# A change to a kernel

A Trainium2 kernel in raw Bass. Each change is traced through the code before it is run; then its result is given, and at the end why.

## The inputs

From the reference program:

~~~python
D_MODEL = 1024
BATCH = 1
SEQ = 512
DEPTH = 2
N_A_LAYERS = DEPTH // 2
N_B_LAYERS = DEPTH - N_A_LAYERS
EPS = 1e-6
NEG_INF = -1e30
ROPE_THETA = 10000.0
GLA_HEADS = 4
GLA_DK = D_MODEL // (2 * GLA_HEADS)
GLA_DV = D_MODEL // GLA_HEADS
GLA_GATE_RANK = 16
GLA_TAU = 16.0
GLA_CHUNK = 64
GLA_IN = 2 * GLA_HEADS * GLA_DK + 2 * GLA_HEADS * GLA_DV + GLA_GATE_RANK
NSA_HEADS = 16
NSA_KV_HEADS = 4
NSA_GROUP = NSA_HEADS // NSA_KV_HEADS
NSA_HEAD_DIM = D_MODEL // NSA_HEADS
CMP_BLOCK = 32
CMP_STRIDE = 16
CMP_HIDDEN = 4 * NSA_HEAD_DIM
SEL_BLOCK = 64
SEL_TOPK = 16
WINDOW = 512
NSA_QCHUNK = 32
NSA_IN = NSA_HEADS * NSA_HEAD_DIM + 3 * NSA_HEADS
NSA_KV_OUT = 6 * NSA_KV_HEADS * NSA_HEAD_DIM
FORCE_SCORE = 1e4
FFN_DIM = 2816
CONV_WIDTH = 3
gather_blocks = jax.vmap(jax.vmap(lambda blocks, ix: blocks[ix]))
DIFF_HEADS = 4
DIFF_HEAD_DIM = 64
DIFF_WIDTH = DIFF_HEADS * 2 * DIFF_HEAD_DIM
SB_HEADS = 8
SB_HEAD_DIM = 64
SB_WIDTH = SB_HEADS * SB_HEAD_DIM
def setup_inputs(seed=0):
    out = dict(first_inputs(seed))
    for name, value in second_inputs(seed + 1).items():
        if name != "x":
            out[name + "_2"] = value
    return out
def setup_inputs(seed=0):
    import zlib
    import numpy as np
    out = dict(_drawn_inputs(seed))
    spreads = {}
    factors = {'gla_norm': 3.294,
     'kv_norm': 7.964,
     'cmp_pe_k': 8.0,
     'cmp_pe_v': 4.544,
     'norm_attn_2': 2.814,
     'b_gate_2': 8.0,
     'diff_subln_2': 4.931,
     'norm_ffn_2': 3.137,
     'norm_final_2': 2.828}
    for name, (base, spread) in spreads.items():
        noise = np.random.default_rng([zlib.crc32(name.encode()), seed]).standard_normal(out[name].shape)
        drawn = base * np.exp(spread * noise) if base else spread * noise
        out[name] = __import__('jax').numpy.asarray(drawn.astype(out[name].dtype))
    for name, factor in factors.items():
        out[name] = (out[name] * factor).astype(out[name].dtype)
    return out
~~~

## The kernel

This version passes the check below. Parts that the changes do not touch are left out, as marked.

~~~python
from contextlib import ExitStack
import numpy as np
import concourse.bass as bass
from concourse import mybir
ALU = mybir.AluOpType
ACT = mybir.ActivationFunctionType
F32 = mybir.dt.float32
F32R = mybir.dt.float32r
BF16 = mybir.dt.bfloat16
U16 = mybir.dt.uint16
AX_X = mybir.AxisListType.X
P = 128
T = 512
D = 1024
KT = D // P
TT = T // P
FFN = 2816
FT = FFN // P
EPS = 1e-6
NEG = -1e30
GLA_HEADS, GLA_DK, GLA_DV, GLA_TAU, GLA_RANK = 4, 128, 256, 16.0, 16
LEVELS = 7
NSA_HEADS, NSA_KV, DH = 16, 4, 64
# ... lines 24 to 30 stand in the diff
RING = 4
UNIT = KT * P
U_GLA = 1 + 4 + 4 + 8 + 8
U_FFN = 2 * FT + FT
U_NSA_KV = 12
# ... lines 36 to 40 left out
START = {}
_u = 0
for _name, _n in (("gla", U_GLA), ("gla_o", U_RES), ("ffn0", U_FFN), ("kv", U_NSA_KV), ("cmp", U_CMP),
# ... lines 44 to 46 left out
    START[_name] = _u
    _u += _n
UNITS = _u
# ... lines 50 to 56 stand in the diff
N_COLS = _c
CONST = {}
# ... lines 59 to 66 left out
def constants():
    out = np.zeros((P, N_CONST), np.float32)
    def put(name, a):
        lo, hi = CONST[name]
        out[:, lo:hi] = np.asarray(a, np.float32).reshape(P, hi - lo)
# ... lines 72 to 77 left out
    half = DH // 2
    rot = np.zeros((P, P))
# ... lines 80 to 104 left out
def build(nc, x_in, weights, params, consts, masks, out, stop=None):
    ctx = ExitStack()
    with ctx:
# ... lines 108 to 110 left out
        def at(name, shape, dt, offset):
            return nc.alloc_sbuf_tensor_at(name, shape, dt, offset=first_byte + 4 * offset)
        def words(n):
            lo = top[0]
            top[0] += -(-n // 8) * 8
            return lo
# ... lines 117 to 119 left out
        o_XH = words(KT * T)
        o_XL = words(KT * T)
        o_ring = words(RING * 2 * UNIT)
        o_const = words(N_CONST)
        o_par = words(N_COLS)
# ... lines 125 to 131 stand in the diff
        assert o_A + 25690 <= SBUF_WORDS, o_A
        X = at("X", [P, KT, T], F32, o_X)
        XH = at("XH", [P, KT, T], F32R, o_XH)
        XL = at("XL", [P, KT, T], F32R, o_XL)
        w_raw = [at(f"w_raw{s}", [P, KT, P], F32, o_ring + 2 * s * UNIT) for s in range(RING)]
        w_lo = [at(f"w_lo{s}", [P, KT, P], F32R, o_ring + 2 * s * UNIT) for s in range(RING)]
        w_hi = [at(f"w_hi{s}", [P, KT, P], F32R, o_ring + (2 * s + 1) * UNIT) for s in range(RING)]
        const_sb = at("const_sb", [P, N_CONST], F32, o_const)
        par_sb = at("par_sb", [P, N_COLS], F32, o_par)
        rstd = at("rstd", [P, T], F32, o_rstd)
        ss = at("ss", [P, T], F32, o_ss)
        sq = at("sq", [P, 2, T], F32, o_sq)
        o_s = [o_small]
        def small(name, shape, dt=F32):
# ... lines 146 to 152 stand in the diff
        ident_bf = small("ident_bf", [P, P], BF16)
        def C(name):
            lo, hi = CONST[name]
            return const_sb[:, lo:hi]
        def PAR(name):
            lo, hi = COLS[name]
            return par_sb[:, lo:hi]
        ident, ones_m, rot_m, cos_t, sin_t = C("ident"), C("ones"), C("rot"), C("cos"), C("sin")
# ... lines 161 to 193 left out
        g_ol = at("g_ol", [P, 8, T], F32R, o_A + 8192)
        g_osq = at("g_osq", [P, 2, T], F32, o_A + 18432)
# ... lines 196 to 227 stand in the diff
        h_dk = at("h_dk", [P, 4, T], F32, o_A + 2048)
        h_dv = at("h_dv", [P, TT, T], F32, o_A + 4096)
# ... lines 230 to 258 left out
        bank = [ctx.enter_context(nc.psum_tensor(f"bank{b}", [P, T], F32)) for b in range(8)]
        s_const = sem("const_in")
# ... lines 261 to 263 left out
        s_hi = sem("w_hi_ready")
        s_w = sem("unit_split")
        s_used = sem("unit_used")
# ... lines 267 to 280 left out
        s_y, s_yt, s_yc, s_out = (sem("out_" + n) for n in ("y_ready", "yT_ready", "y_copied", "stored"))
        gs = {n: sem("gla_" + n) for n in (
# ... lines 283 to 290 stand in the diff
            "ml")}
        block = ctx.enter_context(nc.Block())
# ... lines 293 to 308 left out
        def _(sp):
# ... lines 310 to 315 left out
            if used_units:
# ... lines 317 to 323 left out
                for u in range(rounds * RING, used_units):
                    sp.wait_ge(s_used, u - RING + 1)
                    sp.dma_start(w_raw[u % RING][:, :, :], weights[u]).then_inc(s_raw[u % RING], 16)
            for c in range(TT):
                sp.wait_ge(s_yc, 2 * c + 2)
                sp.dma_start(out[0, c * P:(c + 1) * P, :], y_tok[:, c, :]).then_inc(s_out, 16)
# ... lines 330 to 338 stand in the diff
            if used_units:
                rounds = used_units // RING
# ... lines 341 to 346 left out
        def _(pe):
# ... lines 348 to 451 left out
                            nc.tensor.matmul(bank[4 + c][:, :], g_a[:, c * P:(c + 1) * P], PAR("w_alpha"),
                                             start=True, stop=True).then_inc(gs["apre"], 1)
# ... lines 454 to 508 left out
            def nsa():
# ... lines 510 to 525 left out
                for t in range(U_NSA_KV):
                    if t >= 4:
                        pe.wait_ge(ns["evac"], t - 3)
# ... lines 529 to 533 left out
                aux(U_NSA_KV - 1)
# ... lines 535 to 652 stand in the diff
                e0 = U_HYB * ly
                def aux(t):
                    if t < 8:
                        pe.wait_ge(hs["evac"], e0 + t + 1)
                        if t or ly:
                            pe.wait_ge(hs["rope"], 8 * ly + t)
                        nc.tensor.matmul(bank[4][:, :], rot_m, h_raw[:, t % 2, :], start=True, stop=True)\
                            .then_inc(hs["rot"], 1)
# ... lines 661 to 816 left out
        def _(act):
            steps = [0]
            def own(ins):
                steps[0] += 1
                ins.then_inc(s_act, 1)
                act.wait_ge(s_act, steps[0])
# ... lines 823 to 905 left out
                def o_hi(f):
                    act.wait_ge(gs["ot"], f + 1)
                    nc.scalar.activation(g_oh[:, f, :], g_o[:, f, :], ACT.Copy).then_inc(gs["oh"], 1)
# ... lines 909 to 921 left out
            def nsa():
# ... lines 923 to 929 left out
                for k in range(KT):
                    nc.scalar.activation(XH2[:, k, :], X[:, k, :], ACT.Copy, scale=gain(KV_MIX_GAIN, k)).then_inc(ns["xh2"], 1)
                for t in range(4):
                    act.wait_ge(ns["evac"], t + 1)
                    if t == 0:
                        act.wait_ge(ns["yl"], 1)
# ... lines 936 to 995 stand in the diff
                    act.wait_ge(hs["vT"], 8 * ly + m + 1)
                    dst, f = (h_dv, m) if m < 4 else (h_sv, m - 4)
                    nc.scalar.activation(dst[:, :, f * P:(f + 1) * P], bank[5][:, :].rearrange("p (c k) -> p c k", c=TT),
                                         ACT.Copy).then_inc(hs["vc"], 1)
# ... lines 1000 to 1012 left out
                units = DIFF_HEADS * TT
# ... lines 1014 to 1118 left out
        def _(dve):
            steps = [0]
            V = nc.vector
            def own(ins):
                steps[0] += 1
                ins.then_inc(s_dve, 1)
                dve.wait_ge(s_dve, steps[0])
# ... lines 1126 to 1187 left out
            def rotate(dst, raw, b, done):
                V.tensor_tensor(n_t1[:, :], raw, cos_t, ALU.mult)
                own(V.tensor_tensor(n_t2[:, :], bank[b][:, :], sin_t, ALU.mult))
                for d, r in dst:
                    ins = V.tensor_tensor(d, n_t1[r, :], n_t2[r, :], ALU.add)
                ins.then_inc(done, 1)
            def gla():
# ... lines 1195 to 1217 left out
                    V.tensor_tensor(dst, b, rstd[:, :], ALU.mult).then_inc(gs["evac"], 1)
# ... lines 1219 to 1273 left out
                for c in range(TT - 1):
                    for h in range(H4):
# ... lines 1276 to 1279 left out
                        else:
                            if h == 0:
                                dve.wait_ge(gs["state"], 4 * c)
                            ins = V.scalar_tensor_tensor(g_state[:, h, :], g_state[:, h, :], g_elast[:, h, c:c + 1], b,
                                                         ALU.mult, ALU.add)
                        ins.then_inc(gs["state"], 1)
                for h in range(H4):
                    dve.wait_ge(gs["ors"], h + 1)
                    for f in (2 * h, 2 * h + 1):
                        lo_ = COLS["gla_norm"][0] + f
# ... lines 1290 to 1293 left out
                    for f in (2 * h, 2 * h + 1):
                        dve.wait_ge(gs["oh"], f + 1)
# ... lines 1296 to 1298 left out
            def nsa():
                dve.wait_ge(s_rstd, 3)
                for k in range(KT):
                    dve.wait_ge(ns["xh2"], k + 1)
# ... lines 1303 to 1314 stand in the diff
                    if 2 <= t <= 5:
                        dve.wait_ge(ns["yh"], t - 1)
                    if t in (8, 9):
                        dve.wait_ge(ns["vT"], t - 7)
                    V.tensor_tensor(raw, bank[t % 4][:, :], rstd[:, :], ALU.mult).then_inc(ns["evac"], 1)
                def lower(t):
                    raw = n_raw[:, t % 2, :]
                    dve.wait_ge(ns["evac"], t + 1)
                    own(V.tensor_copy(n_yt_h[:, :], raw))
                    own(V.tensor_tensor(n_yt_l[:, :], raw, n_yt_h[:, :].bitcast(F32), ALU.subtract))
# ... lines 1325 to 1332 stand in the diff
                    dve.wait_ge(ns["rot"], m + 1)
                    rotate([(n_k[m // 2][d:d + DH, 2 * (m % 2) + e, :], slice(DH * e, DH * e + DH))
                            for e in range(2) for d in (0, DH)], n_raw[:, t % 2, :], 4, ns["rope"])
                for t in range(U_NSA_KV):
                    evac(t)
                    if t < 4:
# ... lines 1339 to 1413 stand in the diff
                n0 = HYB_N[ly]
                u0 = START[f"hyb{ly}"]
# ... lines 1416 to 1418 left out
                lo_ = COLS["subln"][0] + ly
                V.tensor_scalar(h_sub[:, ly:ly + 1], par_sb[:, lo_:lo_ + 1], 1.0 - lam_init, None, ALU.mult)
                dve.wait_ge(s_rstd, n0 + 1)
                def rot(t):
# ... lines 1423 to 1426 left out
                    V.tensor_tensor(dst[:, t % 4, :], h_t1[:, :], h_t2[:, :], ALU.add).then_inc(hs["rope"], 1)
# ... lines 1428 to 1589 left out
def lay_out(a):
# ... lines 1591 to 1598 left out
    qk, kv, r0, a0 = 512, 1024, 2048, 3072
    low = np.concatenate([np.zeros((D, P - GLA_RANK), g.dtype), g[:, a0:]], axis=1)
    units = [_units(low, P), _units(g[:, :a0], a0), _units(a["gla_w_o"][0], D)]
# ... lines 1602 to 1608 stand in the diff
    for ly in range(2):
        units.append(_units(a["w_in_2"][ly], U_HYB * P))
# ... lines 1611 to 1617 left out
    def put(name, x):
        lo, hi = COLS[name]
        params[:, lo:hi] = x.reshape(P, hi - lo)
# ... lines 1621 to 1632 left out
    up[0] = a["gla_b_alpha"][0]
    up[P - GLA_RANK:] = a["gla_w_alpha_up"][0]
# ... lines 1635 to 1641 stand in the diff
    lam = np.zeros((P, 8), np.float32)
    lam[:DH] = a["diff_lambda_2"].transpose(2, 0, 1).reshape(DH, 8)
    put("lam", lam)
    return stream, params
def kernel(**inputs):
# ... lines 1647 to 1654 left out
    args = [nc.dram_tensor(n, v.shape, mybir.dt.from_np(v.dtype), kind="ExternalInput").ap() for n, v in arrays.items()]
    args.append(nc.dram_tensor("out_dram", (1, T, D), F32, kind="ExternalOutput").ap())
# ... lines 1657 to 1659 left out
~~~

## The check

Each version is built for the chip and then run in the instruction-level simulator with its race detector on. The run must end, and the outputs must be finite and agree with the reference within bounds. A version can fail by a data race, a semaphore race, a deadlock, NaN or inf, wrong values, a read of memory that it has not written, or a refusal by the build. The simulator fills memory that was never written with NaN and refuses most reads of bytes that still belong to an earlier tile.

## Change 1, to the kernel above

~~~diff
--- before.py
+++ after.py
@@ -24,7 +24,7 @@
 CMP_BLOCK, CMP_STRIDE, CMP_HIDDEN = 32, 16, 256
 N_CMP = (T - CMP_BLOCK) // CMP_STRIDE + 1
 NC_PAD = 32
-YW = T + CMP_STRIDE
+YW = NSA_KV * T + CMP_STRIDE
 DIFF_HEADS, SB_HEADS = 4, 8
 QSCALE = DH ** -0.5
 SBUF_WORDS = 53200
@@ -50,7 +50,7 @@
 COLS = {}
 _c = 0
 for _name, _n in (("gain", 11 * KT), ("conv_w", 2 * 3 * 2 * FT), ("conv_b", 2 * 2 * FT), ("b_gate", 2 * 16),
-                  ("subln", 2), ("gla_norm", 8), ("w_alpha", 512), ("pe", 2 * 16 * 2), ("w2k", 256),
+                  ("subln", 2), ("gla_norm", 8), ("w_alpha", 512), ("pe", 2 * 16), ("w2k", 256),
                   ("w2v", 128), ("lam", 2 * 4)):
     COLS[_name] = (_c, _c + _n)
     _c += _n
@@ -125,7 +125,7 @@
         o_rstd = words(T)
         o_ss = words(T)
         o_sq = words(2 * T)
-        o_small = words(664)
+        o_small = words(800)
         o_masks = words(MASKS * P // 2)
         o_A = words(0)
         HID = FT * T
@@ -146,7 +146,7 @@
             n = int(np.prod(shape[1:])) * (2 if dt == BF16 else 4) // 4
             t = at(name, shape, dt, o_s[0])
             o_s[0] += (n + 7) // 8 * 8
-            assert o_s[0] <= o_small + 664
+            assert o_s[0] <= o_small + 800
             return t
         masks_bf = at("masks_bf", [P, MASKS, P], BF16, o_masks)
         causal_bf, sb_neg_bf = masks_bf[:, 8, :], masks_bf[:, 9, :]
@@ -196,32 +196,30 @@
         g_ors = at("g_ors", [P, T], F32, o_A + 18432 + 2 * T)
         XH2 = at("XH2", [P, KT, T], F32R, o_A + 14592)
         XL2 = at("XL2", [P, KT, T], F32R, o_A + 14592 + 4096)
-        n_yh = [at(f"n_yh{s}", [P, NSA_KV, YW], F32R, o_A + s * 4 * YW) for s in range(2)]
-        n_yl = [at(f"n_yl{s}", [P, NSA_KV, YW], F32R, o_A + (2 + s) * 4 * YW) for s in range(2)]
+        n_yh = [at(f"n_yh{s}", [P, YW], F32R, o_A + s * YW) for s in range(2)]
+        n_yl = [at(f"n_yl{s}", [P, YW], F32R, o_A + (2 + s) * YW) for s in range(2)]
         n_k = [at(f"n_k{s}", [P, NSA_KV, T], F32, o_A + 8448 + 2048 * s) for s in range(2)]
         n_v = [at(f"n_v{s}", [P, TT, NSA_KV * DH], F32, o_A + 12544 + 1024 * s) for s in range(2)]
         o_N = o_A + 22784
         n_raw = at("n_raw", [P, 2, T], F32, o_N)
-        n_t1 = at("n_t1", [P, T], F32, o_N + 1024)
-        n_t2 = at("n_t2", [P, T], F32, o_N + 1536)
-        n_yt_h = at("n_yt_h", [P, T], F32R, o_N + 1024)
-        n_yt_l = at("n_yt_l", [P, T], F32R, o_N + 1536)
-        n_qraw = at("n_qraw", [P, 8, T], F32, o_XH)
-        n_qrot = at("n_qrot", [P, 8, T], F32, o_XL)
+        n_t1 = at("n_t1", [P, T], F32, o_sq)
+        n_t2 = at("n_t2", [P, T], F32, o_sq + T)
+        n_yt_h = at("n_yt_h", [P, T], F32R, o_sq)
+        n_yt_l = at("n_yt_l", [P, T], F32R, o_sq + T)
+        n_qp = at("n_qp", [P, NSA_HEADS, T], F32, o_XH)
+        n_hT = at("n_hT", [P, 2, CMP_HIDDEN], F32, o_N + 1024)
         n_hid = at("n_hid", [P, 2, 2, P], F32, o_N + 2048)
-        n_kc = small("n_kc", [P, P])
-        n_vc = small("n_vc", [NC_PAD, NSA_KV, DH])
-        n_pe = at("n_pe", [P, 4], F32, o_N + 2560)
-        n_peh = at("n_peh", [P, 2, 16, 2], F32R, o_N + 2568)
-        n_pel = at("n_pel", [P, 2, 16, 2], F32R, o_N + 2632)
-        n_gate = at("n_gate", [P, TT, 48], F32, o_N + 2696)
-        n_PT = at("n_PT", [P, 2, TT, T], F32, o_A)
-        n_P = at("n_P", [P, 2, 2, T], F32, o_A + 4096)
-        n_pc = at("n_pc", [P, NSA_HEADS, TT, NC_PAD], F32, o_A + 6144)
-        n_sc = [at(f"n_sc{s}", [P, T], F32, o_A + 4096 + s * T) for s in range(2)]
+        n_kc = small("n_kc", [P, NSA_KV, 2, NC_PAD])
+        n_bd = at("n_bd", [P, NSA_KV, 2, P], F32, o_N + 1024)
+        n_peh = at("n_peh", [P, 2, 16], F32R, o_N + 2560)
+        n_pel = at("n_pel", [P, 2, 16], F32R, o_N + 2592)
+        n_gate = at("n_gate", [P, TT, 48], F32, o_N + 2624)
+        n_st = at("n_st", [P, 2, P], F32, o_N + 2048)
+        n_PT = at("n_PT", [P, 2, 4, TT, P], F32, o_A)
+        n_P = at("n_P", [P, 4, T], F32, o_A + 4096)
+        n_sc = [at(f"n_sc{s}", [P, T], F32, o_A + 2048 + s * T) for s in range(2)]
+        n_pcT = at("n_pcT", [P, 4, T], F32, o_A + 6144)
         n_cst = small("n_cst", [P, 3, 16])
-        n_pcT = at("n_pcT", [NC_PAD, 2, T], F32, o_N)
-        n_st = at("n_st", [P, 4, P], F32, o_N + 1024)
         n_oh = at("n_oh", [P, 8, T], F32R, o_A + 14592)
         n_ol = at("n_ol", [P, 8, T], F32R, o_A + 14592 + 4096)
         h_dq = at("h_dq", [P, 4, T], F32, o_A)
@@ -283,8 +281,8 @@
             "evac", "vT", "vc", "silu", "apre", "soft", "g", "cum", "b", "D", "E", "Z", "mm", "ev", "qd", "kd", "kdT",
             "kdc", "o", "oc", "st", "state", "osq", "on", "ors", "ot", "oh", "ol")}
         ns = {n: sem("nsa_" + n) for n in (
-            "xh2", "xl2", "evac", "yh", "yl", "rot", "rope", "vT", "vc", "hid", "kvc", "kvcc", "gT", "gate", "cs",
-            "csub", "cmax", "ce", "p", "s", "mx", "exp", "w", "t", "tc", "pT", "pTc", "pv", "oh", "o")}
+            "xh2", "xl2", "evac", "yh", "yl", "rot", "rope", "vT", "vc", "hid", "hT", "hTc", "kvc", "kvcc", "gT",
+            "gate", "p0", "cs", "csub", "cmax", "ce", "p", "s", "mx", "exp", "w", "t", "tc", "pT", "pTc", "pv", "oh", "o")}
         hs = {n: sem("hyb_" + n) for n in (
             "evac", "rot", "rope", "vT", "vc", "gate", "lp", "lsum", "le", "lam", "s", "mx", "exp", "w", "t", "tc", "pv",
             "osq", "on", "ors", "od", "odh", "odl", "z", "ln", "sp", "cum", "a", "spv", "osh", "osl", "mevac", "mt", "m", "mh",
@@ -330,9 +328,11 @@
             sp.wait_ge(s_out, 16 * TT)
         @block.gpsimd
         def _(pool):
+            pool.wait_ge(s_const, 48)
+            ones_unit = ones_m[:, None, :].broadcast_to([P, KT, P])
             def split(s, landed, hi):
                 pool.wait_ge(s_raw[s], landed)
-                nc.gpsimd.tensor_copy(w_hi[s][:, :, :], w_raw[s][:, :, :]).then_inc(s_hi, 1)
+                nc.gpsimd.tensor_tensor(w_hi[s][:, :, :], w_raw[s][:, :, :], ones_unit, ALU.mult).then_inc(s_hi, 1)
                 pool.wait_ge(s_hi, hi)
                 nc.gpsimd.tensor_tensor(w_lo[s][:, :, :], w_raw[s][:, :, :], w_hi[s][:, :, :].bitcast(F32),
                                         ALU.subtract).then_inc(s_w, 1)
@@ -535,118 +535,127 @@
                 pe.wait_ge(ns["yh"], 4)
                 pe.wait_ge(ns["yl"], 4)
                 pe.wait_ge(s_rstd, 3)
-                for i in range(4):
-                    kv, jt = i // 2, i % 2
-                    b = bank[6 + i % 2]
-                    if i >= 2:
-                        pe.wait_ge(ns["hid"], i - 1)
-                    o = b[:, 0:P].rearrange("p (h n) -> p h n", n=NC_PAD)
-                    for half in range(2):
-                        u = START["cmp"] + 2 * i + half
-                        pe.wait_ge(s_w, u + 1)
-                        for r in range(KT):
-                            ip = half * KT + r
-                            blocks = slice(2 * ip, 2 * ip + CMP_STRIDE * (NC_PAD - 1) + 1, CMP_STRIDE)
-                            first, last = ip == 0, ip == 2 * KT - 1
-                            for w, y, e in ((w_hi, n_yh, n_peh), (w_hi, n_yl, n_pel), (w_lo, n_yh, n_peh)):
-                                lhs = w[u % RING][:, r, :]
-                                nc.tensor.matmul(o, lhs, y[kv][:, :, blocks], start=first and w is w_hi and y is n_yh,
-                                                 stop=False, skip_group_check=True)
-                                mm = nc.tensor.matmul(b[:, P:P + 2], lhs, e[:, kv, ip, :], start=False,
-                                                      stop=last and w is w_lo, skip_group_check=True)
-                        mm.then_inc(s_used, 1)
-                pe.wait_ge(ns["hid"], 4)
-                pe.wait_ge(ns["rope"], 4)
-                pe.wait_ge(ns["vc"], 4)
-                for jt in range(2):
-                    mm = nc.tensor.matmul(bank[4][:, 0:P], PAR("w2k")[:, jt * P:(jt + 1) * P], n_hid[:, 0, jt, :],
-                                          start=jt == 0, stop=jt == 1)
-                mm.then_inc(ns["kvc"], 1)
-                for g in range(NSA_KV):
+                for kv in range(2):
+                    o = bank[6 + kv][:, 0:CMP_HIDDEN]
+                    for ip in range(16):
+                        u = START["cmp"] + 4 * kv + ip // 4
+                        i = ip % 4
+                        if i == 0:
+                            pe.wait_ge(s_w, u + 1)
+                        blocks = slice(2 * ip, 2 * ip + CMP_STRIDE * (P - 1) + 1, CMP_STRIDE)
+                        for n, (w, y, e) in enumerate(((w_hi, n_yh, n_peh), (w_hi, n_yl, n_pel), (w_lo, n_yh, n_peh))):
+                            rhs = w[u % RING][:, 2 * i:2 * i + 2, :].rearrange("p a b -> p (a b)")
+                            nc.tensor.matmul(o, y[kv][:, blocks], rhs, start=ip == 0 and n == 0, stop=False)
+                            mm = nc.tensor.matmul(o, e[:, kv, ip:ip + 1].broadcast_to([P, P]), rhs, start=False,
+                                                  stop=ip == 15 and n == 2)
+                        if i == 3:
+                            mm.then_inc(s_used, 1)
+                def hidden_turn(kv):
+                    pe.wait_ge(ns["hid"], kv + 1)
                     for jt in range(2):
-                        mm = nc.tensor.matmul(bank[5][0:NC_PAD, g * DH:(g + 1) * DH],
-                                              n_hid[:, 1, jt, g * NC_PAD:(g + 1) * NC_PAD],
-                                              PAR("w2v")[:, jt * DH:(jt + 1) * DH], start=jt == 0, stop=jt == 1)
-                mm.then_inc(ns["kvc"], 1)
+                        mm = nc.tensor.transpose(bank[4 + kv][:, jt * P:(jt + 1) * P], n_hT[:, kv, jt * P:(jt + 1) * P], ident)
+                    mm.then_inc(ns["hT"], 1)
+                def compressed():
+                    pe.wait_ge(ns["hTc"], 2)
+                    for jt in range(2):
+                        mm = nc.tensor.matmul(bank[6][:, 0:P], PAR("w2k")[:, jt * P:(jt + 1) * P], n_hid[:, 0, jt, :],
+                                              start=jt == 0, stop=jt == 1)
+                    mm.then_inc(ns["kvc"], 1)
+                    for g in range(NSA_KV):
+                        for jt in range(2):
+                            for copy in range(4):
+                                rows = slice(copy * NC_PAD, (copy + 1) * NC_PAD)
+                                mm = nc.tensor.matmul(bank[7][rows, g * DH:(g + 1) * DH],
+                                                      n_hid[:, 1, jt, g * NC_PAD:(g + 1) * NC_PAD],
+                                                      PAR("w2v")[:, jt * DH:(jt + 1) * DH], start=jt == 0, stop=jt == 1)
+                    mm.then_inc(ns["kvc"], 1)
+                def query(e):
+                    raw = n_raw[:, (e + 1) % 2, :]
+                    rd = e // 2
+                    pe.wait_ge(ns["evac"], U_NSA_KV + 1 + e + 1)
+                    if e:
+                        pe.wait_ge(ns["rope"], 4 + e)
+                    nc.tensor.matmul(bank[4][:, :], rot_m, raw, start=True, stop=True).then_inc(ns["rot"], 1)
+                    if e == 0:
+                        pe.wait_ge(ns["kvcc"], 5)
+                    if e % 2 == 0 and rd >= 2:
+                        pe.wait_ge(ns["csub"], rd - 1)
+                    for c in range(TT):
+                        lo_ = c * P + e % 2 * 64
+                        mm = nc.tensor.matmul(bank[6 + rd % 2][:, lo_:lo_ + 64], raw[:, c * P:(c + 1) * P], n_kc[:, rd, :, :],
+                                              start=True, stop=True)
+                    mm.then_inc(ns["cs"], 1)
+                def cmp_turn(rd, b):
+                    pe.wait_ge(ns["p"], rd + 1)
+                    if rd:
+                        pe.wait_ge(ns["pTc"], rd)
+                    for c in range(TT):
+                        mm = nc.tensor.transpose(bank[b][:, c * P:(c + 1) * P], n_sc[rd % 2][:, c * P:(c + 1) * P], ident)
+                    mm.then_inc(ns["pT"], 1)
                 u0 = START["nsa_q"]
                 for t in range(U_NSA_Q):
                     pe.wait_ge(ns["evac"], U_NSA_KV + t - 3)
                     tile(u0 + t, t % 4, XH2, XL2, ns["xl2"] if t == 0 else None)
+                    if t == 0:
+                        pe.wait_ge(ns["rope"], 4)
+                        pe.wait_ge(ns["vc"], 4)
+                        hidden_turn(0)
+                        hidden_turn(1)
                     if t == 1:
+                        compressed()
                         pe.wait_ge(ns["evac"], U_NSA_KV + 1)
-                        pe.wait_ge(ns["kvcc"], 2)
                         turn(5, n_raw[:, 0, :], ns["gT"])
                     if t >= 2:
-                        q_rot(t - 2)
-                q_rot(7)
-                for rd in range(4):
-                    if rd >= 2:
-                        pe.wait_ge(ns["csub"], rd - 1)
-                    r = slice(DH * (rd % 2), DH * (rd % 2) + DH)
-                    for i in range(4):
-                        hq = 8 * (rd // 2) + 2 * i + rd % 2
-                        g = hq // 4
-                        for c in range(TT):
-                            at_ = (i * TT + c) * NC_PAD
-                            mm = nc.tensor.matmul(bank[6 + rd % 2][:, at_:at_ + NC_PAD], n_qraw[r, hq // 2, c * P:(c + 1) * P],
-                                                  n_kc[r, g * NC_PAD:(g + 1) * NC_PAD], start=True, stop=True)
-                    mm.then_inc(ns["cs"], 1)
-                pe.wait_ge(ns["p"], 4)
-                pe.wait_ge(ns["gate"], 1)
+                        query(t - 2)
+                    if t == 5 or t == 7:
+                        pe.wait_ge(ns["gate"], 1)
+                        cmp_turn((t - 5) // 2, 5)
+                query(7)
+                cmp_turn(2, 5)
                 pe.wait_ge(ns["rope"], 12)
-                units = NSA_HEADS * TT
-                for n in range(units + 2):
-                    if n < units:
-                        hq, i = n // TT, n % TT
-                        r = slice(DH * (hq % 2), DH * (hq % 2) + DH)
+                pe.wait_ge(ns["pTc"], 3)
+                pe.wait_ge(ns["csub"], 4)
+                jobs = NSA_HEADS * TT * 2
+                for q in range(jobs + 5):
+                    if q == 4:
+                        cmp_turn(3, 0)
+                    if q < jobs:
+                        e, i, par, c = q // 16, q // 4 % 4, q // 2 % 2, q % 2
                         S = (i + 1) * P
-                        if n >= 2:
-                            pe.wait_ge(ns["exp"], 2 * (n - 1))
-                        for c in range(2):
-                            b = bank[4 + 2 * (n % 2) + c]
-                            nc.tensor.matmul(b[:, 0:S], n_qrot[r, hq // 2, i * P:S], n_k[c][r, hq // 4, 0:S],
-                                             start=True, stop=False)
-                            nc.tensor.matmul(b[:, i * P:S], ident_bf[:, :], causal_bf, start=False, stop=True)\
-                                .then_inc(ns["s"], 1)
-                    if 1 <= n <= units:
-                        m = n - 1
-                        hq, i = m // TT, m % TT
+                        b = bank[4 + q % 4]
+                        if q >= 4:
+                            pe.wait_ge(ns["exp"], q - 3)
+                        nc.tensor.matmul(b[:, 0:S], n_qp[:, 2 * e + par, i * P:S], n_k[c][:, e // 2, 0:S], start=True, stop=False)
+                        nc.tensor.matmul(b[:, i * P:S], ident_bf[:, :], causal_bf, start=False, stop=True)\
+                            .then_inc(ns["s"], 1)
+                    if 3 <= q < jobs + 3:
+                        m = q - 3
+                        i = m // 4 % 4
                         pe.wait_ge(ns["w"], m + 1)
-                        if m:
-                            pe.wait_ge(ns["tc"], 2 * m)
-                        for c in range(2):
-                            for j in range(i + 1):
-                                mm = nc.tensor.transpose(bank[2 + c][:, j * P:(j + 1) * P],
-                                                         n_P[:, m % 2, c, j * P:(j + 1) * P], ident)
-                            mm.then_inc(ns["t"], 1)
-                        if i == 1:
-                            if hq:
-                                pe.wait_ge(ns["pTc"], hq)
-                            for c in range(TT):
-                                mm = nc.tensor.transpose(bank[1][0:NC_PAD, c * P:(c + 1) * P], n_pc[:, hq, c, :], ident)
-                            mm.then_inc(ns["pT"], 1)
-                    if n >= 2 and (n - 2) % TT == TT - 1:
-                        hq = (n - 2) // TT
-                        g = hq // 4
-                        o = bank[0][DH * (hq % 2):DH * (hq % 2) + DH, :]
-                        pe.wait_ge(ns["tc"], 2 * TT * (hq + 1))
-                        pe.wait_ge(ns["pTc"], hq + 1)
-                        if hq % 2 == 0 and hq:
-                            pe.wait_ge(ns["o"], hq // 2)
-                        for c in range(2):
-                            for j in range(TT):
-                                nc.tensor.matmul(o[:, j * P:T], n_v[c][:, j, g * DH:(g + 1) * DH], n_PT[:, c, j, j * P:T],
-                                                 start=c == 0 and j == 0, stop=False)
-                        nc.tensor.matmul(o, n_vc[:, g, :], n_pcT[:, hq % 2, :], start=False, stop=True)\
-                            .then_inc(ns["pv"], 1)
+                        if m >= 3:
+                            pe.wait_ge(ns["tc"], m - 2)
+                        for j in range(i + 1):
+                            mm = nc.tensor.transpose(bank[1 + m % 3][:, j * P:(j + 1) * P], n_P[:, m % 4, j * P:(j + 1) * P], ident)
+                        mm.then_inc(ns["t"], 1)
+                    if q >= 8 and q % 4 == 0:
+                        n = (q - 8) // 4
+                        e, i = n // 4, n % 4
+                        g = e // 2
+                        pe.wait_ge(ns["tc"], 4 * n + 4)
+                        if i == 0:
+                            pe.wait_ge(ns["pTc"], g + 1)
+                            if e:
+                                pe.wait_ge(ns["o"], e)
+                            nc.tensor.matmul(bank[0][:, :], n_bd[:, g, e % 2, :], n_pcT[:, g, :], start=True, stop=False,
+                                             skip_group_check=True)
+                        for j in range(i + 1):
+                            for c in range(2):
+                                for par in range(2):
+                                    mm = nc.tensor.matmul(bank[0][par * DH:(par + 1) * DH, i * P:(i + 1) * P],
+                                                          n_v[c][:, j, g * DH:(g + 1) * DH], n_PT[:, n % 2, 2 * par + c, j, :],
+                                                          start=False, stop=j == i and c == 1, skip_group_check=True)
+                        mm.then_inc(ns["pv"], 1)
                 residual(3, "nsa_o", n_oh, n_ol, ns["o"], 0, 4)
-            def q_rot(e):
-                pe.wait_ge(ns["evac"], U_NSA_KV + 1 + e + 1)
-                if e == 0:
-                    pe.wait_ge(ns["kvcc"], 2)
-                else:
-                    pe.wait_ge(ns["rope"], 4 + e)
-                nc.tensor.matmul(bank[4][:, :], rot_m, n_qraw[:, e, :], start=True, stop=True).then_inc(ns["rot"], 1)
             def hybrid(ly):
                 n0 = HYB_N[ly]
                 u0 = START[f"hyb{ly}"]
@@ -936,60 +945,69 @@
                     for e in range(2):
                         head = 2 * (t % 2) + e
                         r = slice(DH * e, DH * e + DH)
-                        nc.scalar.activation(n_yh[t // 2][0:DH, head, 0:T], n_raw[r, t % 2, :], ACT.Copy)
-                        ins = nc.scalar.activation(n_yh[t // 2][DH:P, head, 0:T - 1], n_raw[r, t % 2, 1:T], ACT.Copy)
+                        nc.scalar.activation(n_yh[t // 2][0:DH, head * T:(head + 1) * T], n_raw[r, t % 2, :], ACT.Copy)
+                        ins = nc.scalar.activation(n_yh[t // 2][DH:P, head * T:(head + 1) * T - 1], n_raw[r, t % 2, 1:T], ACT.Copy)
                     ins.then_inc(ns["yh"], 1)
                 for m in range(4):
                     v_copy(m)
-                for i in range(4):
-                    act.wait_ge(s_used, START["cmp"] + 2 * i + 2)
-                    own(nc.scalar.activation(n_pe[:, i:i + 1], bank[6 + i % 2][:, P:P + 1], ACT.Copy))
-                    nc.scalar.activation(n_hid[:, i // 2, i % 2, :], bank[6 + i % 2][:, 0:P], ACT.Gelu_apprx_tanh,
-                                         bias=n_pe[:, i:i + 1]).then_inc(ns["hid"], 1)
+                for kv in range(2):
+                    act.wait_ge(s_used, START["cmp"] + 4 * kv + 4)
+                    nc.scalar.activation(n_hT[:, kv, :], bank[6 + kv][:, 0:CMP_HIDDEN], ACT.Gelu_apprx_tanh).then_inc(ns["hid"], 1)
+                for kv in range(2):
+                    act.wait_ge(ns["hT"], kv + 1)
+                    nc.scalar.activation(n_hid[:, kv, :, :], bank[4 + kv][:, 0:CMP_HIDDEN].rearrange("p (j n) -> p j n", j=2),
+                                         ACT.Copy).then_inc(ns["hTc"], 1)
                 act.wait_ge(ns["kvc"], 1)
-                nc.scalar.activation(n_kc[:, :], bank[4][:, 0:P], ACT.Copy).then_inc(ns["kvcc"], 1)
+                act.wait_ge(ns["p0"], 1)
+                for par in range(2):
+                    r = slice(par * DH, (par + 1) * DH)
+                    ins = nc.scalar.activation(n_kc[r, :, par, :], bank[6][r, 0:P].rearrange("p (g n) -> p g n", g=NSA_KV), ACT.Copy)
+                ins.then_inc(ns["kvcc"], 1)
                 act.wait_ge(ns["kvc"], 2)
-                nc.scalar.activation(n_vc[:, :, :], bank[5][0:NC_PAD, 0:NSA_KV * DH].rearrange("p (g d) -> p g d", g=NSA_KV),
-                                     ACT.Copy).then_inc(ns["kvcc"], 1)
+                for copy in range(4):
+                    r = slice(copy * NC_PAD, (copy + 1) * NC_PAD)
+                    nc.scalar.activation(n_bd[r, :, copy // 2, copy % 2 * DH:(copy % 2 + 1) * DH],
+                                         bank[7][r, 0:NSA_KV * DH].rearrange("p (g d) -> p g d", g=NSA_KV), ACT.Copy)\
+                        .then_inc(ns["kvcc"], 1)
                 act.wait_ge(ns["gT"], 1)
                 nc.scalar.activation(n_gate[:, :, :], bank[5][:, :].rearrange("p (c k) -> p c k", c=TT)[:, :, 0:48],
                                      ACT.Sigmoid).then_inc(ns["gate"], 1)
                 nc.scalar.preload_act_table_set("natural_log_exp_and_others")
-                for rd in range(4):
+                def cmp_exp(rd):
                     act.wait_ge(ns["cmax"], rd + 1)
                     s = n_sc[rd % 2]
                     nc.scalar.activation(s[:, :], s[:, :], ACT.Exp).then_inc(ns["ce"], 1)
-                units = NSA_HEADS * TT
-                def o_hi(a):
-                    act.wait_ge(ns["pv"], 2 * a + 2)
-                    nc.scalar.activation(n_oh[:, a, :], bank[0][:, :], ACT.Copy).then_inc(ns["oh"], 1)
-                for n in range(units + 4):
-                    if n < units:
-                        S = (n % TT + 1) * P
-                        if n >= 2:
-                            act.wait_ge(ns["tc"], 2 * (n - 1))
-                        for c in range(2):
-                            act.wait_ge(ns["mx"], 2 * n + c + 1)
-                            nc.scalar.activation(n_P[:, n % 2, c, 0:S], bank[4 + 2 * (n % 2) + c][:, 0:S], ACT.Exp,
-                                                 bias=n_st[:, 0, 2 * n + c:2 * n + c + 1],
-                                                 accum_out=n_st[:, 1, 2 * n + c:2 * n + c + 1]).then_inc(ns["exp"], 1)
-                    if 1 <= n <= units:
-                        m = n - 1
-                        hq, i = m // TT, m % TT
-                        if i == 0 and hq:
-                            act.wait_ge(ns["pv"], hq)
-                        for c in range(2):
-                            act.wait_ge(ns["t"], 2 * m + c + 1)
-                            nc.scalar.activation(n_PT[:, c, 0:i + 1, i * P:(i + 1) * P],
-                                                 bank[2 + c][:, 0:(i + 1) * P].rearrange("p (j t) -> p j t", t=P), ACT.Copy)\
-                                .then_inc(ns["tc"], 1)
-                        if i == 2:
-                            act.wait_ge(ns["pT"], hq + 1)
-                            if hq >= 2:
-                                act.wait_ge(ns["pv"], hq - 1)
-                            nc.scalar.activation(n_pcT[:, hq % 2, :], bank[1][0:NC_PAD, :], ACT.Copy).then_inc(ns["pTc"], 1)
-                    if n >= 3 and (n - 3) % (2 * TT) == 2 * TT - 1:
-                        o_hi((n - 3) // (2 * TT))
+                def cmp_copy(rd, b):
+                    act.wait_ge(ns["pT"], rd + 1)
+                    nc.scalar.activation(n_pcT[:, rd, :], bank[b][:, :], ACT.Copy).then_inc(ns["pTc"], 1)
+                cmp_exp(0)
+                for rd in range(1, 4):
+                    cmp_exp(rd)
+                    cmp_copy(rd - 1, 5)
+                jobs = NSA_HEADS * TT * 2
+                for q in range(jobs + 6):
+                    if q == 5:
+                        cmp_copy(3, 0)
+                    if q < jobs:
+                        S = (q // 4 % 4 + 1) * P
+                        if q >= 4:
+                            act.wait_ge(ns["t"], q - 3)
+                        act.wait_ge(ns["mx"], q + 1)
+                        nc.scalar.activation(n_P[:, q % 4, 0:S], bank[4 + q % 4][:, 0:S], ACT.Exp, bias=n_st[:, 0, q:q + 1],
+                                             accum_out=n_st[:, 1, q:q + 1]).then_inc(ns["exp"], 1)
+                    if 4 <= q < jobs + 4:
+                        m = q - 4
+                        n, i = m // 4, m // 4 % 4
+                        if m % 4 == 0 and n >= 2:
+                            act.wait_ge(ns["pv"], n - 1)
+                        act.wait_ge(ns["t"], m + 1)
+                        nc.scalar.activation(n_PT[:, n % 2, m % 4, 0:i + 1, :],
+                                             bank[1 + m % 3][:, 0:(i + 1) * P].rearrange("p (j t) -> p j t", t=P), ACT.Copy)\
+                            .then_inc(ns["tc"], 1)
+                    if q >= 21 and (q - 21) % 16 == 0:
+                        e = (q - 21) // 16
+                        act.wait_ge(ns["pv"], 4 * e + 4)
+                        nc.scalar.activation(n_oh[:, e, :], bank[0][:, :], ACT.Copy).then_inc(ns["oh"], 1)
             def hybrid(ly):
                 n0 = HYB_N[ly]
                 def v_copy(m):
@@ -1303,12 +1321,13 @@
                     V.scalar_tensor_tensor(XL2[:, k, :], X[:, k, :], gain(KV_MIX_GAIN, k), XH2[:, k, :].bitcast(F32),
                                            ALU.mult, ALU.subtract).then_inc(ns["xl2"], 1)
                 u0 = START["kv"]
-                pe_in = PAR("pe").rearrange("p (kv i two) -> p kv i two", kv=2, two=2)
-                own(V.tensor_copy(n_peh[:, :, :, :], pe_in))
-                V.tensor_tensor(n_pel[:, :, :, :], pe_in, n_peh[:, :, :, :].bitcast(F32), ALU.subtract)
+                pe_in = PAR("pe").rearrange("p (kv i) -> p kv i", kv=2)
+                own(V.tensor_copy(n_peh[:, :, :], pe_in))
+                V.tensor_tensor(n_pel[:, :, :], pe_in, n_peh[:, :, :].bitcast(F32), ALU.subtract)
                 for s in range(2):
                     for y in (n_yh, n_yl):
-                        V.memset(y[s][:, :, T - 1:YW].bitcast(F32), 0.0)
+                        V.memset(y[s][DH:P, T - 1:NSA_KV * T:T].bitcast(F32), 0.0)
+                        V.memset(y[s][:, NSA_KV * T:YW].bitcast(F32), 0.0)
                 def evac(t):
                     dve.wait_ge(s_used, u0 + t + 1)
                     raw = n_raw[:, t % 2, :]
@@ -1325,8 +1344,8 @@
                     for e in range(2):
                         head = 2 * (t % 2) + e
                         r = slice(DH * e, DH * e + DH)
-                        V.tensor_copy(n_yl[t // 2][0:DH, head, 0:T], n_yt_l[r, :].bitcast(F32))
-                        ins = V.tensor_copy(n_yl[t // 2][DH:P, head, 0:T - 1], n_yt_l[r, 1:T].bitcast(F32))
+                        V.tensor_copy(n_yl[t // 2][0:DH, head * T:(head + 1) * T], n_yt_l[r, :].bitcast(F32))
+                        ins = V.tensor_copy(n_yl[t // 2][DH:P, head * T:(head + 1) * T - 1], n_yt_l[r, 1:T].bitcast(F32))
                     ins.then_inc(ns["yl"], 1)
                 def key(t):
                     m = (t - 4) % 4 + 2 * (t // 8)
@@ -1339,75 +1358,85 @@
                         lower(t)
                     if t - 1 in (4, 5, 8, 9):
                         key(t - 1)
+                V.memset(n_kc[:, :, :, :], 0.0)
+                dve.wait_ge(ns["hTc"], 2)
+                V.memset(n_bd[:, :, :, :], 0.0).then_inc(ns["p0"], 1)
                 dve.wait_ge(s_used, START["nsa_q"] + 1)
                 dve.wait_ge(ns["vT"], 3)
                 V.tensor_tensor(n_raw[:, 0, :], bank[0][:, :], rstd[:, :], ALU.mult).then_inc(ns["evac"], 1)
+                for par in range(2):
+                    ins = V.memset(n_qp[DH * (1 - par):DH * (2 - par), par:NSA_HEADS:2, :], 0.0)
                 def query(e):
+                    raw = n_raw[:, (e + 1) % 2, :]
                     dve.wait_ge(ns["rot"], 4 + e + 1)
-                    rotate([(n_qrot[:, e, :], slice(0, P))], n_qraw[:, e, :], 4, ns["rope"])
-                for e in range(8):
-                    dve.wait_ge(s_used, START["nsa_q"] + 1 + e + 1)
-                    V.scalar_tensor_tensor(n_qraw[:, e, :], bank[(1 + e) % 4][:, :], QSCALE, rstd[:, :], ALU.mult, ALU.mult)\
-                        .then_inc(ns["evac"], 1)
                     if e:
-                        query(e - 1)
-                query(7)
-                mask = C("cmp_mask")[:, None, :].broadcast_to([P, 4, TT * NC_PAD])
-                dve.wait_ge(ns["gate"], 1)
-                dve.wait_ge(ns["rope"], 12)
+                        dve.wait_ge(ns["rope"], 4 + e)
+                    V.tensor_tensor(n_t1[:, :], raw, cos_t, ALU.mult)
+                    own(V.tensor_tensor(n_t2[:, :], bank[4][:, :], sin_t, ALU.mult))
+                    for par in range(2):
+                        r = slice(par * DH, (par + 1) * DH)
+                        ins = V.tensor_tensor(n_qp[r, 2 * e + par, :], n_t1[r, :], n_t2[r, :], ALU.add)
+                    ins.then_inc(ns["rope"], 1)
+                mask = C("cmp_mask").rearrange("p (c n) -> p c n", c=TT)[:, :, None, :].broadcast_to([P, TT, 4, NC_PAD])
+                valid = C("cmp_valid")[:, :, None].broadcast_to([P, TT, 4])
                 def cmp_scores(rd):
-                    s = n_sc[rd % 2]
-                    dve.wait_ge(ns["cs"], rd + 1)
-                    V.tensor_tensor(s[:, :].rearrange("p (h m) -> p h m", h=4),
-                                    bank[6 + rd % 2][:, :].rearrange("p (h m) -> p h m", h=4), mask, ALU.add)\
-                        .then_inc(ns["csub"], 1)
+                    s = n_sc[rd % 2][:, :].rearrange("p (c h n) -> p c h n", c=TT, h=4)
+                    b = bank[6 + rd % 2][:, :].rearrange("p (c h n) -> p c h n", c=TT, h=4)
+                    dve.wait_ge(ns["cs"], 2 * rd + 2)
+                    if rd >= 2:
+                        dve.wait_ge(ns["pT"], rd - 1)
+                    V.tensor_tensor(s, b, mask, ALU.add).then_inc(ns["csub"], 1)
                     dve.wait_ge(ns["csub"], rd + 1)
-                    s3 = s[:, :].rearrange("p (m n) -> p m n", n=NC_PAD)
+                    s3 = n_sc[rd % 2][:, :].rearrange("p (m n) -> p m n", n=NC_PAD)
                     own(V.tensor_reduce(n_cst[:, 0, :], s3, AX_X, ALU.max))
                     V.tensor_tensor(s3, s3, n_cst[:, 0, :, None].broadcast_to([P, 16, NC_PAD]), ALU.subtract)\
                         .then_inc(ns["cmax"], 1)
                 def cmp_weights(rd):
                     s3 = n_sc[rd % 2][:, :].rearrange("p (m n) -> p m n", n=NC_PAD)
-                    first = 8 * (rd // 2) + rd % 2
-                    heads = slice(first, first + 7, 2)
                     dve.wait_ge(ns["ce"], rd + 1)
                     own(V.tensor_reduce(n_cst[:, 1, :], s3, AX_X, ALU.add))
                     own(V.reciprocal(n_cst[:, 2, :], n_cst[:, 1, :]))
-                    r4 = n_cst[:, 2, :].rearrange("p (h c) -> p h c", c=TT)
-                    own(V.tensor_tensor(r4, r4, n_gate[:, :, heads].rearrange("p c h -> p h c"), ALU.mult))
-                    own(V.tensor_tensor(r4, r4, C("cmp_valid")[:, None, :].broadcast_to([P, 4, TT]), ALU.mult))
-                    for i in range(4):
-                        ins = V.tensor_tensor(n_pc[:, first + 2 * i, :, :], s3[:, i * TT:(i + 1) * TT, :],
-                                              n_cst[:, 2, i * TT:(i + 1) * TT, None].broadcast_to([P, TT, NC_PAD]), ALU.mult)
-                    ins.then_inc(ns["p"], 1)
-                for rd in range(4):
-                    cmp_scores(rd)
-                    cmp_weights(rd)
-                units = NSA_HEADS * TT
-                def scale(m):
-                    hq, i = m // TT, m % TT
-                    S = (i + 1) * P
-                    dve.wait_ge(ns["exp"], 2 * m + 2)
-                    st = n_st[:, 2, 2 * m:2 * m + 2]
-                    own(V.reciprocal(st, n_st[:, 1, 2 * m:2 * m + 2]))
-                    own(V.tensor_tensor(st, st, n_gate[:, i, 16 + hq:48:16], ALU.mult))
-                    for c in range(2):
-                        w = n_P[:, m % 2, c, 0:S]
-                        ins = V.tensor_scalar(w, w, n_st[:, 2, 2 * m + c:2 * m + c + 1], None, ALU.mult)
-                    ins.then_inc(ns["w"], 1)
-                for n in range(units + 4):
-                    if n < units:
-                        S = (n % TT + 1) * P
-                        for c in range(2):
-                            dve.wait_ge(ns["s"], 2 * n + c + 1)
-                            V.tensor_reduce(n_st[:, 0, 2 * n + c:2 * n + c + 1], bank[4 + 2 * (n % 2) + c][:, 0:S], AX_X,
-                                            ALU.max, negate=True).then_inc(ns["mx"], 1)
-                    if 1 <= n <= units:
-                        scale(n - 1)
-                    if n >= 3 and (n - 3) % (2 * TT) == 2 * TT - 1:
-                        a = (n - 3) // (2 * TT)
-                        dve.wait_ge(ns["oh"], a + 1)
-                        V.tensor_tensor(n_ol[:, a, :], bank[0][:, :], n_oh[:, a, :].bitcast(F32), ALU.subtract)\
+                    r4 = n_cst[:, 2, :].rearrange("p (c h) -> p c h", c=TT)
+                    own(V.tensor_tensor(r4, r4, n_gate[:, :, 4 * rd:4 * rd + 4], ALU.mult))
+                    own(V.tensor_tensor(r4, r4, valid, ALU.mult))
+                    V.tensor_tensor(s3, s3, n_cst[:, 2, :, None].broadcast_to([P, 16, NC_PAD]), ALU.mult).then_inc(ns["p"], 1)
+                for e in range(8):
+                    dve.wait_ge(s_used, START["nsa_q"] + 1 + e + 1)
+                    if e == 1:
+                        dve.wait_ge(ns["gT"], 1)
+                    if e >= 2:
+                        dve.wait_ge(ns["cs"], e - 1)
+                        dve.wait_ge(ns["rope"], 4 + e - 1)
+                    V.scalar_tensor_tensor(n_raw[:, (e + 1) % 2, :], bank[(1 + e) % 4][:, :], QSCALE, rstd[:, :], ALU.mult,
+                                           ALU.mult).then_inc(ns["evac"], 1)
+                    if e:
+                        query(e - 1)
+                    if e >= 2:
+                        dve.wait_ge(ns["gate"], 1)
+                        (cmp_scores if e % 2 == 0 else cmp_weights)(e // 2 - 1)
+                query(7)
+                cmp_scores(3)
+                cmp_weights(3)
+                jobs = NSA_HEADS * TT * 2
+                for q in range(jobs + 8):
+                    if q < jobs:
+                        S = (q // 4 % 4 + 1) * P
+                        dve.wait_ge(ns["s"], q + 1)
+                        V.tensor_reduce(n_st[:, 0, q:q + 1], bank[4 + q % 4][:, 0:S], AX_X, ALU.max, negate=True)\
+                            .then_inc(ns["mx"], 1)
+                    if 1 <= q <= jobs:
+                        m = q - 1
+                        e, i, par, c = m // 16, m // 4 % 4, m // 2 % 2, m % 2
+                        dve.wait_ge(ns["exp"], m + 1)
+                        w = n_P[:, m % 4, 0:(i + 1) * P]
+                        col = 16 * (c + 1) + 2 * e + par
+                        own(V.reciprocal(n_st[:, 1, m:m + 1], n_st[:, 1, m:m + 1]))
+                        V.tensor_scalar(w, w, n_st[:, 1, m:m + 1], n_gate[:, i, col:col + 1], ALU.mult, ALU.mult)\
+                            .then_inc(ns["w"], 1)
+                    if q >= 22 and (q - 22) % 16 == 0:
+                        e = (q - 22) // 16
+                        dve.wait_ge(ns["oh"], e + 1)
+                        V.tensor_tensor(n_ol[:, e, :], bank[0][:, :], n_oh[:, e, :].bitcast(F32), ALU.subtract)\
                             .then_inc(ns["o"], 1)
                 projected(3, "nsa_o", 4)
             def hybrid(ly):
@@ -1602,7 +1631,7 @@
     units += ffn(a["ffn_w_up"][0], a["ffn_w_down"][0])
     units += [_units(a["nsa_w_kv"], 1536)]
     for w in (a["cmp_k_w1"], a["cmp_v_w1"]):
-        units.append(w.reshape(2, KT, P, 2, P).transpose(3, 0, 2, 1, 4).reshape(4, P, KT, P))
+        units.append(w.reshape(4, 4, P, CMP_HIDDEN).transpose(0, 2, 1, 3).reshape(4, P, KT, P))
     w = a["nsa_w_in"][0]
     units += [_units(_padded(w[:, D:]), P), _units(w, D), _units(a["nsa_w_o"][0], D)]
     units += ffn(a["ffn_w_up"][1], a["ffn_w_down"][1])
@@ -1635,7 +1664,7 @@
     put("w_alpha", up)
     pe = np.stack([a["cmp_pe_k"], a["cmp_pe_v"]])
     pe = pe.reshape(2, 16, P).transpose(2, 0, 1)
-    put("pe", np.stack([pe, pe], axis=-1))
+    put("pe", pe)
     w2 = a["cmp_k_w2"].reshape(2, P, DH).transpose(1, 0, 2)
     put("w2k", np.concatenate([w2, w2], axis=-1))
     put("w2v", a["cmp_v_w2"].reshape(2, P, DH).transpose(1, 0, 2))
~~~

### Trace

1. Hunks in order.
- `YW` becomes 2064, and COLS `pe` goes from 64 to 32 columns.
- `o_small` goes from 664 to 800 words.
- The `n_*` buffers move: `n_t1`, `n_t2`, `n_yt_*` to `o_sq`, `n_qp` over XH and XL. `n_hT`, `n_bd` and a smaller `n_st` are new, and `n_PT`, `n_P`, `n_sc`, `n_pcT` are laid out again.
- Semaphores `hT`, `hTc`, `p0` are added.
- Pool: a wait on `s_const`, and the split multiplies by ones.
- PE: compression with swapped operands, `query`, `cmp_turn`, and 128 jobs.
- ACT and DVE: matching parts.
- Host: unit packing and `pe`.

2. Space. N_COLS falls from 1450 to 1418 (1456 to 1424 rounded) and small grows by 136, a net +104 words, or 416 bytes. N_CONST and lines 117 to 119 are partly out of sight, so the total cannot be formed. Inside small, `n_vc` (256) leaves and `n_kc` gains 128, so its own assert has room.

3. Overlaps under `o_A`. `n_yh` and `n_yl` end at 4*2064 = 8256, below `n_k` at 8448. `n_PT` is 0..4096, `n_P` 4096..6144, `n_pcT` 6144..8192. Under `o_N`: raw 0..1024, `n_hT` and `n_bd` from 1024 up to 2048, `n_hid` and `n_st` from 2048, peh 2560, pel 2592, gate 2624..2816. 22784+2816 = 25600, below 25690.

4. Pool. Does 48 hold? `build` takes `consts`, `params`, `masks`, three DMAs of 16; the issuing lines are left out. The value of `ones` is also left out; its use as the matrix of sums fits 1.0. The operand is SBUF, which Pool may read.

5. Compression input. The largest block column is 30+16*127 = 2062 < 2064. Rows DH.. at columns 511, 1023, 1535, 2047 have no copy; the strided memset fills them, and 2048..2063 are zeroed. The memsets precede `yl` on DVE, ACT waits for `yl` 1, and PE waits for `yh` 4 and `yl` 4. Column h*32+n reads h*512+16n+2ip; n = 31 runs into the next head, finite padding.

6. Weights. `w.reshape(4, 4, P, CMP_HIDDEN)` puts row block 4*unit+i at `2*i:2*i+2`, which is ip's slice. The `e` broadcast adds the position term to every row, replacing the bias. `start` is set once per kv, and both matmuls cover the same 128x256. `s_used` rises once per unit, eight in all; ACT waits for 4 and 8 above the start.

7. Turning the hidden layer. `hidden_turn` writes banks 4 and 5 after `rope` 4 and `vc` 4, so the key and value readers are done. `n_bd` shares bytes with `n_hT`; its memset waits for `hTc` 2, which follows both transposes. `n_kc` is zeroed before `p0`, and ACT waits for `p0`. `compressed` writes banks 6 and 7 after `hTc` 2, so both gelu reads are done.

8. The four copies into bank 7 start at partitions 0, 32, 64, 96. Do the interleaved starts damage each other? The Trainium skill's PSUM page says `first_mm` clears one bank over the quadrants written, so groups in different quadrants are independent. The next g starts after both jt are done. Copy index 2*(e%2)+par matches the `n_pcT` row block h.

9. Query slots. e=0 uses raw slot 1, e=1 slot 0 after `gT` 1. e=2 waits for `cs` 1 and `rope` 5; e=7 waits for `cs` 6 and `rope` 10. Both readers of each slot are covered. `n_qp` zeros complement the rows that `query` writes, and its memset comes after `s_used` for nsa_q tile 0, so earlier PE reads of XH and XL are finished. The contraction over 128 rows then equals the half-row product, with `n_k` duplicated in both halves.

10. Is there a cycle? PE t=5 issues query(3), then `cmp_turn(0)` needs `p` 1. DVE gives it at e=3, needing tile 4 and `cs` 2 (PE t=3). At t=7, `p` 2 comes at e=5, needing tile 6 and `cs` 4 (t=5), both earlier. `pTc` 1 follows ACT's exp(1), from `cmp_scores(1)` at e=4. query(7) needs `evac` 21 (e=7) and `rope` 11. `cmp_turn(2)` needs `p` 3 (e=7) and `pTc` 2 after exp(2). Each is met.

11. `n_sc[0]` is rewritten at rd=2 after `pT` 1, and rd=3 after `pT` 2. Scores are laid out (c h n), and mask, valid and gates are reordered to match. The mask operand has three free dims, fitting the three-dim patterns. `n_kc[:, rd, :, :]` has 2x32 elements against 64 outputs; the counts agree, but the builder's view of the differing dims is unseen.

12. Jobs, start. Banks 4 to 7 are free after `rope` 12, `pTc` 3, `csub` 4. q=4 waits for `exp` 1. `cmp_turn(3, 0)` uses bank 0, whose last tile was evacuated at e=7. At q=8, pv waits only for `pTc` 1: may it overwrite bank 0 before ACT's `cmp_copy(3, 0)`? It also waits for `tc` 4; that copy (m=3) is at ACT q=7, behind `cmp_copy` at q=5. The skill's PSUM page calls the ScalarE queue strict FIFO, and the attached increment fires on completion, so the older copy is over. `n_sc[1]` lies in `n_PT` slot 1, first written for m=4 after `t` 5, issued behind the q=4 transposes.

13. Jobs, middle. At q=24 PE opens e=1 with `o` 1, from DVE at q=22 after `oh` 1 from ACT at q=21, which waits for `pv` 4 (PE q=20). None needs PE q=24. Transpose m=21 waits for `tc` 19, the copy of m=18 on the same bank. ACT exp 24 waits for `t` 21, freeing its `n_P` slot. `n_PT` slot n waits for `pv` n-1.

14. Jobs, end. Last transposes q=130, last pv q=132 (range 133), `oh` q=133 (134), `o` q=134 (136). Nothing is left unincremented. `residual` is left out; it still receives eight `o`.

15. Accumulation in bank 0: the `n_bd` matmul starts over all 128x512, so all later `start=False` writes add. Rows par*64 and columns i*128 match, with j ≤ i. Two pointer scalars in `tensor_scalar` are both F32, and the gate column 16*(c+1)+2e+par gives head 2e+par.

16. `sq` reuse: DVE waits for `s_rstd` 3 first, and its last `n_t1` read is in query(7), before the output projection. The hidden norm lines cannot be checked.

17. No fault was found. The riskiest access is bank 0 at q=8, closed by `pe.wait_ge(ns["tc"], 4 * n + 4)` with ACT's order. What remains is hidden: the ones constant, `s_const`, total space and shape checks. The forecast is a pass.

Verdict before the run: it passes the check (chance of passing: 78 in 100).

### Result

The version passed the check.

## Why change 1 passed

A near version was refused by the build:

~~~text
IndexError: index 4 for dimension 1 is out of range [0, 4) for [128, 4, 2, 128]. Note bass does not support negative indexing.
  line 1685, in kernel: build(nc, *args)
  line 346, in build: @block.tensor
  line 804, in _: nsa()
  line 649, in nsa: nc.tensor.matmul(bank[0][:, :], n_bd[:, g, e % 2, :], n_pcT[:, g, :], start=True, stop=False,
~~~

From that version to this one:

~~~diff
--- before.py
+++ after.py
@@ -617,5 +617,5 @@
                 pe.wait_ge(ns["csub"], 4)
                 jobs = NSA_HEADS * TT * 2
-                for q in range(jobs + 9):
+                for q in range(jobs + 5):
                     if q == 4:
                         cmp_turn(3, 0)
@@ -1431,5 +1431,6 @@
                         w = n_P[:, m % 4, 0:(i + 1) * P]
                         col = 16 * (c + 1) + 2 * e + par
-                        V.tensor_scalar(w, w, n_st[:, 1, m:m + 1], n_gate[:, i, col:col + 1], ALU.divide, ALU.mult)\
+                        own(V.reciprocal(n_st[:, 1, m:m + 1], n_st[:, 1, m:m + 1]))
+                        V.tensor_scalar(w, w, n_st[:, 1, m:m + 1], n_gate[:, i, col:col + 1], ALU.mult, ALU.mult)\
                             .then_inc(ns["w"], 1)
                     if q >= 22 and (q - 22) % 16 == 0:
~~~

The PE job loop runs past its last job so that the delayed stages can drain: transposes lag by three, and the value products come eight trips after the first job of their group of four. The bound must stop after the last product and before another begins. `for q in range(jobs + 5):` does this. With jobs = 128, the last trip is q = 132. There `n = (q - 8) // 4` gives 31, so e = 7 and g = 3, the last valid index of `n_bd`, and this is the last product.

With `range(jobs + 9)` the loop reaches q = 136. That value passes `q >= 8 and q % 4 == 0`, giving n = 32, e = 8, g = 4. Since i = 0, `n_bd[:, g, e % 2, :]` is indexed by 4 in a dimension of 4. The message names this index, shape and line, and the build refused it. The rule comes from the message: an index must lie in [0, 4). The other hunk, which replaces `ALU.divide` by a reciprocal and `ALU.mult`, is not what the message reports; whether the divide alone would have failed is not shown.

The shorter bound drops nothing: `t` ends at q = 130, and `pv` 32 comes at q = 132. ACT's e = 7 trip at q = 133 and DVE's at q = 134 fit ranges of 134 and 136. The neighbouring order in bank 0 is closed by `pe.wait_ge(ns["tc"], 4 * n + 4)`, which puts `cmp_copy(3, 0)` before the first product.

On a chip. No chip run of this version is shown, and a pass in the simulator leaves that open.

The trace in hindsight. The forecast was right. Step 14 decided it: last transposes q=130, last `pv` q=132 in a range of 133, `oh` at 133 of 134, `o` at 134 of 136; all recount correctly. It gave the last trip but did not follow it to g = 3, the index that the near version overran. Steps 2, 4, 14 and 16 rested on left-out lines: total space, the ones constant and the count of 48, `residual`, and the hidden norm lines; step 11 left open the builder's view of differing dims. The pass settles these for the build and simulator only.

To carry over. When a software-pipelined loop has a lagging stage guarded only by a lower bound and a modulus, compute that stage's derived indices at the loop's last value of the counter that passes both and compare them with the buffer's shape.
